# A change to a kernel

A Trainium2 kernel in raw Bass. Each change is traced through the code before it is run; then its result is given, and at the end why.

## The inputs

From the reference program:

~~~python
D_MODEL = 1024
BATCH = 1
SEQ = 256
DEPTH = 1
CHUNK = 64
Q_BLOCK = 128
DSA_HEADS = 8
DSA_HEAD_DIM = D_MODEL // DSA_HEADS
IDX_HEADS = 8
IDX_DIM = 64
IDX_TOPK_MAX = 256
GLA_HEADS = 4
GLA_DK = D_MODEL // 2 // GLA_HEADS
GLA_DV = D_MODEL // GLA_HEADS
GATE_RANK = 16
GATE_TAU = 16.0
N_EXPERTS = 32
TOP_K = 4
D_FF = D_MODEL
SWIGLU_LIMIT = 7.0
SWIGLU_ALPHA = 1.702
EXPERT_BLOCK = 128
EPS = 1e-6
IN_SIZES = (DSA_HEADS * DSA_HEAD_DIM, DSA_HEADS * DSA_HEAD_DIM, DSA_HEADS * DSA_HEAD_DIM,
            IDX_HEADS * IDX_DIM, IDX_DIM, IDX_HEADS,
            GLA_HEADS * GLA_DK, GLA_HEADS * GLA_DK, GLA_HEADS * GLA_DV, GLA_HEADS * GLA_DV,
            GATE_RANK, D_MODEL, D_MODEL)
IN_WIDTH = sum(IN_SIZES)
kernel_name = 'hybrid_dsa_gla_moe_adaln_block'
_drawn_inputs = setup_inputs
def setup_inputs(seed: int = 0) -> dict:
    key = jax.random.key(seed)
    ks = jax.random.split(key, 24)
    D = D_MODEL
    def nrm(k, shape, scale):
        return jax.random.normal(k, shape, jnp.float32) * scale
    return {
        'x': nrm(ks[0], (BATCH, SEQ, D), 1.0),
        'c': nrm(ks[1], (BATCH, D), 1.0),
        'w_ada': nrm(ks[2], (DEPTH, D, 6 * D), D ** -0.5),
        'b_ada': nrm(ks[3], (DEPTH, 6 * D), 0.02),
        'norm1_g': 1.0 + nrm(ks[4], (DEPTH, D), 0.02),
        'w_in': nrm(ks[5], (DEPTH, D, IN_WIDTH), D ** -0.5),
        'w_gate_lr': nrm(ks[6], (DEPTH, GATE_RANK, GLA_HEADS * GLA_DK), GATE_RANK ** -0.5),
        'b_gate': nrm(ks[7], (DEPTH, GLA_HEADS * GLA_DK), 0.1),
        'gla_norm_g': 1.0 + nrm(ks[8], (DEPTH, GLA_DV), 0.02),
        'w_branch_a': nrm(ks[9], (DEPTH, DSA_HEADS * DSA_HEAD_DIM, D), (DSA_HEADS * DSA_HEAD_DIM) ** -0.5),
        'w_branch_b': nrm(ks[10], (DEPTH, GLA_HEADS * GLA_DV, D), (GLA_HEADS * GLA_DV) ** -0.5),
        'w_out': nrm(ks[11], (DEPTH, D, D), D ** -0.5),
        'norm2_g': 1.0 + nrm(ks[12], (DEPTH, D), 0.02),
        'router_w': nrm(ks[13], (DEPTH, D, N_EXPERTS), D ** -0.5),
        'router_b': nrm(ks[14], (DEPTH, N_EXPERTS), 0.01),
        'w_gate_up': nrm(ks[15], (DEPTH, N_EXPERTS, D, 2 * D_FF), D ** -0.5),
        'b_gate_up': nrm(ks[16], (DEPTH, N_EXPERTS, 2 * D_FF), 0.02),
        'w_down': nrm(ks[17], (DEPTH, N_EXPERTS, D_FF, D), D_FF ** -0.5),
        'b_down': nrm(ks[18], (DEPTH, N_EXPERTS, D), 0.02),
        'final_g': 1.0 + nrm(ks[19], (D,), 0.02),
    }
def setup_inputs(seed=0):
    import zlib
    import numpy as np
    out = dict(_drawn_inputs(seed))
    spreads = {}
    factors = {'gla_norm_g': 3.889,
     'b_gate_up': 6.732,
     'b_down': 8.0,
     'final_g': 7.897,
     'router_b': 3.764}
    for name, (base, spread) in spreads.items():
        noise = np.random.default_rng([zlib.crc32(name.encode()), seed]).standard_normal(out[name].shape)
        drawn = base * np.exp(spread * noise) if base else spread * noise
        out[name] = __import__('jax').numpy.asarray(drawn.astype(out[name].dtype))
    for name, factor in factors.items():
        out[name] = (out[name] * factor).astype(out[name].dtype)
    return out
~~~

## The kernel

This version passes the check below. Parts that the changes do not touch are left out, as marked.

~~~python
import itertools
import math
from contextlib import ExitStack
import concourse.bass as bass
from concourse import mybir
F32 = mybir.dt.float32
I32 = mybir.dt.int32
BF16 = mybir.dt.bfloat16
ALU = mybir.AluOpType
ACT = mybir.ActivationFunctionType
AX = mybir.AxisListType
ds = bass.ds
P = 128
# ... lines 14 to 16 left out
GATE_TAU = 16.0
TOP_K = 4
# ... lines 19 to 24 left out
SLOTS = 64
PLAN = (
# ... lines 27 to 39 left out
    + [("gm2", "A"), ("gm3", "A"), ("ab2", "V"), ("wa0", "V"), ("wa1", "V"), ("ab3", "V")]
    + [("wa2", "V"), ("wa3", "V"), ("ab4", "V"), ("wb0", "V"), ("wb1", "V"), ("ab5", "V")]
    + [("wb2", "V"), ("wb3", "V"), ("ab6", "V"), ("wo0", "V"), ("wo2", "V"), ("ab7", "V"), ("wo1", "V"), ("wo3", "V")]
    + [("hh0", "A"), ("hh1", "A"), ("rp0", "A"), ("rl0", "V"), ("hh2", "A"), ("hh3", "A"), ("rp1", "A"), ("rl1", "V"), ("rt", "V"), ("te", "V"), ("wt", "A")]
)
# ... lines 45 to 51 stand in the diff
    + [("qi", 0, "qi1"), ("qa", 0, "qa1"), ("qa", 1, "qa3"), ("qb", 0, "qb1"), ("kb", 0, "kb1"), ("ka", 0, "ka1"),
       ("ka", 1, "ka3"), ("vb", 0, "vb1"), ("vb", 1, "vb3"), ("va", 0, "va1"), ("va", 1, "va3"), ("gb", 0, "gb1"),
       ("gb", 1, "gb3")]
    + [p for r, (kind, c) in enumerate((k, c) for k in ("ga", "gm", "wa", "wb") for c in range(2))
       for p in ((kind, c, f"{kind}{2 * c + 1}"), ("ada", 4 + r, f"sum{r}"))]
    + [("wo", 0, "wo1"), ("wo", 1, "wo3")]
)
PIECE_NO = {(kind, c): n for n, (kind, c, _) in enumerate(PIECES)}
def hybrid_block(nc, x, c, w_ada, b_ada, norm1_g, w_in, w_gate_lr, b_gate, gla_norm_g, w_branch_a, w_branch_b, w_out,
                 norm2_g, router_w, router_b, w_gate_up, b_gate_up, w_down, b_down, final_g, out):
    _, T, D = x.shape
    TT, KT = T // P, D // P
    H = D // P
    IH = 8
    GH = 4
    DV = D // GH
    NCH = T // CHUNK
    RANK = w_gate_lr.shape[1]
    E = w_gate_up.shape[1]
    MAXB = E + T * TOP_K // SLOTS
    NP2 = 4
    assert TT == 2 and KT == 8 and D // GH // 2 == P and w_gate_lr.shape[2] == GH * P and E == 32
    sizes = dict(qa=D, ka=D, va=D, qi=IH * IDX_DIM, ki=IDX_DIM, wi=IH, qb=GH * P, kb=GH * P, vb=D, gb=D, lr=RANK, ga=D, gm=D)
# ... lines 75 to 83 left out
    with ExitStack() as ctx:
        KB = 1024
        base = 16512
        def sb(name, at_kb, shape, dt=F32):
            return nc.alloc_sbuf_tensor_at(name, shape, dt, offset=base + int(at_kb * KB))
        def sem(name):
            return ctx.enter_context(nc.semaphore(name))
        piece = [sb(f"piece{i}", 16 * i, [P, KT, 512]) for i in range(NP2)]
        gu_slot = [sb(f"gu_slot{j}", 8 * j, [P, 2048]) for j in range(8)]
        dn_slot = [sb(f"dn_slot{j}", 64 + 8 * j, [P, 2, D]) for j in range(4)]
        bd = sb("bd", 96, [E, D])
        bias3 = sb("bias3", 100, [3 * E, 2 * D], BF16)
        vb = sb("vb", 64, [P, TT, D])
# ... lines 97 to 101 left out
        S = [None, sb("S1", 72, [P, GH * DV]), sb("S2", 84, [P, GH * DV]), sb("S3", 92, [P, GH * DV])]
# ... lines 103 to 109 left out
        xs = sb("xs", 104, [P, TT, D])
# ... lines 111 to 143 left out
        fgb = sb("fgb", 190, [P, D])
        ident = sb("ident", 194, [P, P])
        ones = sb("ones", 194.5, [P, P])
        inv32 = sb("inv32", 195, [P, P])
        stack = sb("stack", 197.0, [P, 32])
        before = sb("before", 195.5, [P, P])
# ... lines 150 to 179 left out
        rs = small("rs", [P, 8])
        rt_a = small("rt_a", [P, 8])
        rt_b = small("rt_b", [P, 8])
# ... lines 183 to 186 left out
        chosen = sb("chosen", 185.5, [P, TT, E])
        eexp = sb("eexp", 185.75, [P, TT, E])
        wts = sb("wts", 186, [P, TT, E])
        slot_id = sb("slot_id", 186.25, [P, TT, E])
        blocks = sb("blocks", 186.5, [P, E])
        blk_t = sb("blk_t", 186.75, [P, E])
        cum = sb("cum", 187, [P, E])
# ... lines 194 to 200 stand in the diff
        rpart = sb("rpart", 152, [P, T])
        eof = small("eof", [1, MAXB + 1])
        need_w = small("need_w", [1, MAXB + 1])
        table_e = small("table_e", [1, MAXB + 1], I32)
        table_w = small("table_w", [1, MAXB + 1], I32)
# ... lines 206 to 208 left out
        expert_no = small("expert_no", [3 * E, 1])
        of_block = small("of_block", [3 * E, MAXB + 1])
        primer = small("primer", [P, 14])
        usedf = small("usedf", [1, E])
        iota = small("iota", [P, SLOTS])
# ... lines 214 to 219 stand in the diff
        sig = sb("sig", 134, [P, 512])
        ucl = sb("ucl", 136, [P, 512])
        act_t = sb("act_t", 138, [P, 512])
        actT = sb("actT", 140, [P, 4, P])
        ysb = sb("ysb", 142, [P, 512])
        sel = sb("sel", 144, [P, TT, SLOTS])
        selw = sb("selw", 144.5, [P, TT, 2, SLOTS])
        selwT = sb("selwT", 145.5, [P, T])
        wT = sb("wT", 147, [E, T])
        esel = sb("esel", 148, [3 * E, SLOTS], BF16)
        final = sb("final", 0, [P, TT, D])
# ... lines 231 to 238 stand in the diff
        piece_in = [sem(f"piece_in{i}") for i in range(NP2)]
        x_in, wsm_in, wgl_in, late_in = (sem(n) for n in ("x_in", "wsm_in", "wgl_in", "late_in"))
        param_in, param_full, param_out = (sem(n) for n in ("param_in", "param_full", "param_out"))
        g2_in, fg_in, brow_in = sem("g2_in"), sem("fg_in"), sem("brow_in")
        modq_ready = sem("modq_ready")
        pool_step, dve_step, act_step = sem("pool_step"), sem("dve_step"), sem("act_step")
        consts_ready = sem("consts_ready")
        gain1_ready = sem("gain1_ready")
        csig_ready, silc_ready, xss_ready, xvar_ready, xroot_ready, xn_ready = (
            sem(n) for n in ("csig_ready", "silc_ready", "xss_ready", "xvar_ready", "xroot_ready", "xn_ready"))
        softp_ready, gsum_ready, gexp_ready, gdiff_ready, gdec_ready, kd_ready = (
            sem(n) for n in ("softp_ready", "gsum_ready", "gexp_ready", "gdiff_ready", "gdec_ready", "kd_ready"))
        rel_used, at_masked, s_ready = sem("rel_used"), sem("at_masked"), sem("s_ready")
        nmx_ready, exp_ready, prob_ready, gsig_ready = sem("nmx_ready"), sem("exp_ready"), sem("prob_ready"), sem("gsig_ready")
        oss_ready, ovar_ready, oroot_ready, yb_ready = (sem(n) for n in ("oss_ready", "ovar_ready", "oroot_ready", "yb_ready"))
        merged_ready, x2_ready, x2ss_ready, x2var_ready, x2root_ready, h2_ready = (
            sem(n) for n in ("merged_ready", "x2_ready", "x2ss_ready", "x2var_ready", "x2root_ready", "h2_ready"))
        eofc_ready = sem("eofc_ready")
        rneg_ready, rexp_ready, chosen_ready, wts_ready, tables_ready = (
            sem(n) for n in ("rneg_ready", "rexp_ready", "chosen_ready", "wts_ready", "tables_ready"))
        gu_in = [sem(f"gu_in{j}") for j in range(8)]
        dn_in = [sem(f"dn_in{j}") for j in range(4)]
        bgu_in, bd_in = sem("bgu_in"), sem("bd_in")
# ... lines 262 to 268 stand in the diff
        gu_full, gcl_ready, ucl_ready, sig_ready, gs_ready, act_ready = (
# ... lines 270 to 276 stand in the diff
        def tile(name):
            return bank[NUMBER[name] % 8]
        def wait_tile(eng, name):
            eng.wait_ge(tile_full, NUMBER[name] + 1)
        def wait_read(eng, name):
# ... lines 282 to 285 left out
        def wait_out(eng, name):
            eng.wait_ge(out_act if TAKER[name] == "A" else out_dve, OUT_COUNT[name])
        class Steps:
            def __init__(self, eng, own):
                self.eng, self.own, self.count, self.last = eng, own, {}, None
            def __call__(self, ins, signal=None):
# ... lines 292 to 294 left out
                self.last = (signal, self.count[signal.name])
            def settle(self):
                self.eng.wait_ge(*self.last)
        block = ctx.enter_context(nc.Block())
        @block.sync
        def _(sp):
            def load_expert_piece(e, j):
                if j < 8:
                    sp.dma_start(gu_slot[j][:], w_gate_up[0, e, j * P:(j + 1) * P, :] if isinstance(e, int) else
                                 w_gate_up[0, ds(e, 1), j * P:(j + 1) * P, :].rearrange("a p n -> p (a n)")).then_inc(gu_in[j], 16)
                else:
                    i = j - 8
                    rows = slice(2 * i * P, 2 * (i + 1) * P)
                    sp.dma_start(dn_slot[i][:].rearrange("p r n -> p (r n)"),
                                 w_down[0, e, rows, :].rearrange("(p r) n -> p (r n)", r=2) if isinstance(e, int) else
                                 w_down[0, ds(e, 1), rows, :].rearrange("a (p r) n -> p (a r n)", r=2)).then_inc(dn_in[i], 16)
            for n, (kind, i, last) in enumerate(PIECES):
                if n >= NP2:
                    wait_read(sp, PIECES[n - NP2][2])
                sp.dma_start(piece[n % NP2][:], piece_source(kind, i)).then_inc(piece_in[n % NP2], 16)
                if n == 3:
                    sp.dma_start(wsm[:, :, 0:96], columns(w_in, col["ki"], 96)).then_inc(wsm_in, 16)
                    sp.dma_start(wsm[:, :, 96:P], columns(w_in, col["lr"], 32)).then_inc(wsm_in, 16)
                if n == 4:
                    sp.dma_start(wgl[:], w_gate_lr[0]).then_inc(wgl_in, 16)
                if n == 7:
                    sp.dma_start(gng[:], gla_norm_g[0:1, :].to_broadcast([P, DV])).then_inc(late_in, 16)
                    sp.dma_start(wr[:], router_w[0].rearrange("(k p) n -> p k n", p=P)).then_inc(late_in, 16)
                    sp.dma_start(rb[:], router_b[0:1, :]).then_inc(late_in, 16)
                if kind in ("wa", "wb"):
                    wait_tile(sp, "o3")
                    load_expert_piece(0, 8 + 2 * (kind == "wb") + i)
            for j in range(8):
                user = [last for n, (_, _, last) in enumerate(PIECES) if n % NP2 == j // 2][-1]
                wait_read(sp, user)
                load_expert_piece(0, j)
            sp.wait_ge(tables_ready, 1)
            with sp.Fori(1, E) as e:
                free = sp.value_load(table_used[0:1, ds(e, 1)], min_val=1, max_val=MAXB + 1)
                for j in range(12):
                    here, used = (gu_in[j], gu_used[j]) if j < 8 else (dn_in[j - 8], (dn_used + [y_full])[j - 8])
                    sp.wait_ge(here, 16 * e)
# ... lines 337 to 345 stand in the diff
        def _(pool):
            step = Steps(pool, pool_step)
            step(nc.gpsimd.memset(ident[:], 0.0))
            step(nc.gpsimd.memset(ones[:], 1.0))
            step(nc.gpsimd.memset(inv32[:], 1.0 / 32))
            step(nc.gpsimd.memset(stack[:], 0.0))
            step(nc.gpsimd.iota(iota[:], [[1, SLOTS]], base=0, channel_multiplier=0, allow_small_or_imprecise_dtypes=True))
            step.settle()
            step(nc.gpsimd.affine_select(out=ident[:], in_=ident[:], compare_op=ALU.not_equal, fill=1.0, base=0,
                                         pattern=[[-1, P]], channel_multiplier=1))
            for q in range(4):
                v = stack[32 * q:32 * q + 32, :]
                step.settle()
                step(nc.gpsimd.affine_select(out=v, in_=v, compare_op=ALU.not_equal, fill=1.0, base=0,
                                             pattern=[[-1, 32]], channel_multiplier=1))
            step.settle()
            step(nc.gpsimd.affine_select(out=before[:], in_=ones[:], compare_op=ALU.is_gt, fill=0.0, base=0,
                                         pattern=[[1, P]], channel_multiplier=-1))
            step(nc.gpsimd.memset(reset[:], 1.0))
            step.settle()
# ... lines 366 to 372 left out
            pool.dma_start(sc2g[:], norm2_g[0:1, :].to_broadcast([P, D])).then_inc(g2_in, 16)
            for part, dst in ((2, gt1), (3, sh2), (5, gt2), (4, fgb)):
                pool.dma_start(dst[:], b_ada[0:1, part * D:(part + 1) * D].to_broadcast([P, D])).then_inc(brow_in, 16)
# ... lines 376 to 378 left out
            pool.dma_start(bd[:], b_down[0]).then_inc(bd_in, 16)
            wait_out(pool, "ab5")
            pool.dma_start(fgb[:], final_g.rearrange("(a n) -> a n", a=1).to_broadcast([P, D])).then_inc(fg_in, 16)
            step(nc.gpsimd.iota(steps8[:], [[SLOTS, T // SLOTS]], base=0, channel_multiplier=0,
                                allow_small_or_imprecise_dtypes=True))
            step.settle()
            step(nc.gpsimd.memset(steps8[:, 0:1], -1.0))
            for i in range(3):
                step(nc.gpsimd.iota(expert_no[E * i:E * (i + 1), :], [[0, 1]], base=0, channel_multiplier=1,
                                    allow_small_or_imprecise_dtypes=True))
                step.settle()
            step(nc.gpsimd.iota(number[:], [[0, 1]], base=0, channel_multiplier=1,
                                allow_small_or_imprecise_dtypes=True), numbers_ready)
            wait_out(pool, "ab7")
            pool.wait_ge(h2_ready, 4)
            for q in range(2):
                step.settle()
                step(nc.gpsimd.tensor_copy(gt2q[64 * q:64 * q + 64, :], gt2[64 * q:64 * q + 64, 512 * q:512 * q + 512]), gate_ready)
# ... lines 397 to 408 stand in the diff
            A = nc.scalar.activation
            act.dma_start(param_rows[0:KT, :], c[0].rearrange("(k p) -> k p", p=P)).then_inc(param_in, 16)
            act.dma_start(param_rows[KT:3 * KT, :], b_ada[0, 0:2 * D].rearrange("(k p) -> k p", p=P)).then_inc(param_in, 16)
            act.dma_start(param_rows[3 * KT:4 * KT, :], norm1_g[0].rearrange("(k p) -> k p", p=P)).then_inc(param_in, 16)
            act.dma_start(param_rows[4 * KT:4 * KT + GH, :], b_gate[0].rearrange("(h p) -> h p", p=P)).then_inc(param_in, 16)
            act.dma_start(xs[:], x[0].rearrange("(t p) n -> p t n", p=P)).then_inc(x_in, 16)
            def take(name, *ops):
                wait_tile(act, name)
                for n, (o, i, f, kw) in enumerate(ops):
# ... lines 418 to 423 left out
            step(A(params[:], bank[7][:, 0:4 * KT + GH], ACT.Copy), param_out)
            step.settle()
            step(A(csig[:], ccol, ACT.Sigmoid), csig_ready)
            act.wait_ge(x_in, 16)
            for t in range(TT):
                step(A(xn[:, t, :], xs[:, t, :], ACT.Square, accum_out=sq[:, t:t + 1]), xss_ready)
            act.wait_ge(xvar_ready, 1)
            step(A(root[:, 0:TT], sqe[:, 0:TT], ACT.Sqrt), xroot_ready)
            for i in range(4):
                take(f"ada{i}", (modp[i][:], tile(f"ada{i}")[:], ACT.Copy, {}))
            act.wait_ge(gain1_ready, 1)
            take("xT1", *[(hT[:, k, 0:P], tile("xT1")[:, (k % 4) * P:(k % 4 + 1) * P], ACT.Identity,
                           dict(scale=gain1[:, k:k + 1], bias=shift1[:, k:k + 1])) for k in range(4, 8)])
            take("small", (kiT[0:64, :], tile("small")[0:64, 0:T], ACT.Copy, {}),
                 (kiT[64:P, :], tile("small")[0:64, 0:T], ACT.Copy, {}),
                 (wiT[:], tile("small")[64:64 + IH, 0:T], ACT.Copy, dict(scale=float(IH) ** -0.5)),
                 (lrT[:], tile("small")[96:96 + RANK, 0:T], ACT.Copy, {}))
            for i in range(2):
                take(f"qi{i}", (qiT[:, 2 * i:2 * i + 2, :].rearrange("p a b -> p (a b)"), tile(f"qi{i}")[:], ACT.Copy,
                                dict(scale=IDX_DIM ** -0.5)))
            take("wi", (wis[:].rearrange("p t h -> p (t h)"), tile("wi")[:, 0:TT * IH], ACT.Copy, {}))
# ... lines 445 to 447 left out
            step.settle()
            step(A(softp[:], z[:], ACT.Abs))
            step.settle()
            step(A(softp[:], softp[:], ACT.Exp, scale=-1.0))
            step.settle()
            step(A(softp[:], softp[:], ACT.Ln, bias=1.0), softp_ready)
            def take_qk(dst, kind, i):
                take(f"{kind}{i}", (dst[:, 2 * i:2 * i + 2, :].rearrange("p a b -> p (a b)"), tile(f"{kind}{i}")[:], ACT.Copy, {}))
# ... lines 456 to 471 left out
            step(A(decay[:].rearrange("p h n -> p (h n)"), gsum[:].rearrange("p h n -> p (h n)"), ACT.Exp,
                   scale=1.0 / GATE_TAU), gdec_ready)
# ... lines 474 to 519 left out
            for i in range(4):
                wait_tile(act, f"o{i}")
                for j in range(2):
                    step(A(ojunk[:], tile(f"o{i}")[:, j * DV:(j + 1) * DV], ACT.Square,
                           accum_out=sq[:, 2 * i + j:2 * i + j + 1]), oss_ready)
# ... lines 525 to 554 left out
            def take_partial(t):
                take(f"rp{t}", (rpart[:, t * P:(t + 1) * P], tile(f"rp{t}")[:, 0:P], ACT.Copy, {}))
# ... lines 557 to 568 left out
            step(A(warm[:, 1:2], ident[:, 0:1], ACT.Exp))
            for t in range(TT):
                act.wait_ge(rneg_ready, t + 1)
                step(A(eexp[:, t, :], lg[:, t, 0:E], ACT.Exp, bias=nr8[:, t:t + 1]), rexp_ready)
            act.wait_ge(gath_full, 1)
            step(A(gx[:], x_bank[:], ACT.Copy), gx_out)
            act.wait_ge(gxT_full, 1)
            step(A(xg[:].rearrange("p j s -> p (j s)"), x_bank[:], ACT.Copy), xg_out)
            take("wt", (wT[:], tile("wt")[0:E, 0:T], ACT.Copy, {}))
            act.wait_ge(tables_ready, 1)
            nb = act.value_load(table_n[0:1, 0:1], min_val=1, max_val=MAXB)
            with act.Fori(0, nb) as g:
                g1_ = act.snap(g + 1)
                g2_ = act.snap(g + 2)
                act.wait_ge(gu_full, g1_)
                A(sig[:], gu_bank[0][:], ACT.Sigmoid, scale=ALPHA).then_inc(sig_ready, 1)
                act.wait_ge(gath_full, g2_)
                A(gx[:], x_bank[:], ACT.Copy).then_inc(gx_out, 1)
                act.wait_ge(actT_full, g1_)
                A(actT[:].rearrange("p c s -> p (c s)"), a_bank[:], ACT.Copy).then_inc(actT_out, 1)
                act.wait_ge(gxT_full, g2_)
                A(xg[:].rearrange("p j s -> p (j s)"), x_bank[:], ACT.Copy).then_inc(xg_out, 1)
                act.wait_ge(selwT_full, g1_)
                act.wait_ge(sc_full, g1_)
                A(selwT[:], gu_bank[1][:, 0:T], ACT.Copy).then_inc(selw_out, 1)
            step(A(warm[:, 0:1], ident[:, 0:1], ACT.Sqrt))
            for t in range(TT):
                for q in range(2):
                    act.wait_ge(add_done, 2 * t + q + 1)
                    step.settle()
                    step(A(junk2[:, 0:512], xs[:, t, 512 * q:512 * q + 512], ACT.Square, accum_out=sq[:, 2 * q + t:2 * q + t + 1]),
                         fss_ready)
# ... lines 601 to 609 stand in the diff
            step = Steps(dve, dve_step)
            def chain(ins, signal=None):
                step(ins, signal)
                step.settle()
            def inverse_root(n, count, seen, var_ready, root_ready, first=0, done=None):
                c_ = slice(first, first + n)
                dve.wait_ge(*seen)
                chain(V.tensor_scalar(sqe[:, c_], sq[:, c_], 1.0 / count, EPS, ALU.mult, ALU.add), var_ready)
                dve.wait_ge(root_ready, 1 if n > 1 else first + 1)
                chain(V.reciprocal(rt_a[:, c_], root[:, c_]))
                chain(V.tensor_tensor(rt_b[:, c_], rt_a[:, c_], rt_a[:, c_], ALU.mult))
                chain(V.tensor_tensor(rt_b[:, c_], rt_b[:, c_], sqe[:, c_], ALU.mult))
                chain(V.tensor_scalar(rt_b[:, c_], rt_b[:, c_], -0.5, 1.5, ALU.mult, ALU.add))
                chain(V.tensor_tensor(rs[:, c_], rt_a[:, c_], rt_b[:, c_], ALU.mult), done)
# ... lines 624 to 626 left out
            inverse_root(TT, D, (xss_ready, TT), xvar_ready, xroot_ready)
            for t in range(TT):
                step(V.tensor_scalar(xn[:, t, :], xs[:, t, :], rs[:, t:t + 1], None, ALU.mult), xn_ready)
            chain(V.tensor_scalar(bcol[:, KT:2 * KT], bcol[:, KT:2 * KT], 1.0, None, ALU.add))
            wait_tile(dve, "colA")
            step(V.tensor_tensor(shift1[:], tile("colA")[:, 0:KT], bcol[:, 0:KT], ALU.add))
            chain(V.tensor_tensor(gain1[:, 0:4], tile("colA")[:, KT:KT + 4], bcol[:, KT:KT + 4], ALU.add), out_dve)
            chain(V.tensor_tensor(gain1[:, 0:4], gain1[:, 0:4], g1[:, 0:4], ALU.mult))
            def take_xT(i):
                t, half = divmod(i, 2)
                wait_tile(dve, f"xT{i}")
                for j in range(4):
                    k = 4 * half + j
                    step(V.tensor_scalar(hT[:, k, t * P:(t + 1) * P], tile(f"xT{i}")[:, j * P:(j + 1) * P],
                                         gain1[:, k:k + 1], shift1[:, k:k + 1], ALU.mult, ALU.add), out_dve if j == 3 else None)
# ... lines 642 to 644 left out
            chain(V.tensor_tensor(gain1[:, 4:8], tile("colB")[:, 0:4], bcol[:, KT + 4:2 * KT], ALU.add), out_dve)
# ... lines 646 to 650 left out
            chain(V.tensor_tensor_scan(G[:], reset[:], z[:], 0.0, ALU.mult, ALU.add))
# ... lines 652 to 769 left out
            def take_sum(r):
                cols_ = slice(512 * (r % 2), 512 * (r % 2) + 512)
# ... lines 772 to 789 left out
            def take_wo(i):
# ... lines 791 to 795 left out
                cols_ = slice(512 * cc, 512 * cc + 512)
                step(V.tensor_tensor(h2[:, t, cols_], xv, sc2g[:, cols_], ALU.mult))
            def second_norm(t):
# ... lines 799 to 801 left out
                for half in range(2):
                    cols_ = slice(512 * half, 512 * half + 512)
                    step(V.scalar_tensor_tensor(h2[:, t, cols_], h2[:, t, cols_], rs[:, t:t + 1], sh2[:, cols_],
                                                ALU.mult, ALU.add), h2_ready)
            def weigh(r):
# ... lines 807 to 812 left out
                for k in range(1, KT):
                    chain(V.scalar_tensor_tensor(dst[:], w[:, k, :], csig[:, k:k + 1], dst[:], ALU.mult, ALU.add),
# ... lines 815 to 821 left out
            chain(V.tensor_scalar(bgu[:, D:2 * D], bgu[:, D:2 * D], 1.0, None, ALU.add))
# ... lines 823 to 849 left out
            second_norm(0)
            take_wo(1)
            take_wo(3)
            second_norm(1)
            for n, s_ in enumerate(gu_used + dn_used + [y_full]):
# ... lines 855 to 860 stand in the diff
                chain(V.tensor_copy(lg[:, t, 0:E], tile(f"rl{t}")[:, 0:E]), out_dve)
                chain(V.max(r8[:, t, :], lg[:, t, 0:E]))
                step(V.tensor_scalar(nr8[:, t:t + 1], r8[:, t, 0:1], -1.0, None, ALU.mult), rneg_ready)
                chain(V.memset(r8[:, t, TOP_K:8], PAD))
                chain(V.match_replace(lgw[:, t, :], r8[:, t, :], lg[:, t, :], GONE))
                step(V.tensor_scalar(chosen[:, t, :], lgw[:, t, 0:E], GONE, None, ALU.is_equal), chosen_ready)
            wait_tile(dve, "rt")
            for t in range(TT):
                step(V.scalar_tensor_tensor(first_slot[:, t:t + 1], tile("rt")[:, t * E:t * E + 1], 1.0, chosen[:, t, 0:1],
                                            ALU.add, ALU.mult))
            step.settle()
            for t in range(TT):
                ins = V.tensor_scalar(sel[:, t, :], iota[:], 1.0, first_slot[:, t:t + 1], ALU.add, ALU.is_equal)
            ins.then_inc(sel_ready, 1)
            counts = tile("rt")[:, TT * E:TT * E + E]
            dve.wait_ge(numbers_ready, 1)
            chain(V.tensor_tensor(over[:], counts.unsqueeze(2).to_broadcast([P, E, T // SLOTS]),
                                  steps8[:].unsqueeze(1).to_broadcast([P, E, T // SLOTS]), ALU.is_gt))
            chain(V.tensor_reduce(blocks[:], over[:], AX.X, ALU.add))
            chain(V.tensor_tensor_scan(cum[:], ones[:, 0:E], blocks[:], 0.0, ALU.mult, ALU.add))
            chain(V.tensor_scalar(le[:], cum[0:MAXB + 1, :], number[0:MAXB + 1, :], None, ALU.is_le))
# ... lines 882 to 899 stand in the diff
            step(V.tensor_copy(table_e[:], eof[:]))
            step(V.tensor_scalar(need_w[:], eof[:], 16.0, 16.0, ALU.mult, ALU.add))
            chain(V.tensor_scalar(usedf[:], cumx[0:1, :], 1.0, None, ALU.add))
# ... lines 903 to 915 stand in the diff
                ins.then_inc(selw_ready, 1)
            select_weights(0, slice(0, 1))
            dve.wait_ge(gate_ready, 3)
            nb = dve.value_load(table_n[0:1, 0:1], min_val=1, max_val=MAXB)
            with dve.Fori(0, nb) as g:
                g1_ = dve.snap(g + 1)
                e = dve.value_load(table_e[0:1, ds(g + 1, 1)], min_val=0, max_val=E - 1)
                dve.wait_ge(gath_full, g1_)
                dve.wait_ge(selw_ready, g1_)
                V.tensor_scalar(iota[:], iota[:], float(SLOTS), None, ALU.add).then_inc(iota_ready, 1)
                dve.wait_ge(iota_ready, g1_)
                select(e)
                dve.wait_ge(gu_full, g1_)
                V.tensor_scalar(ucl[:], gu_bank[1][:], LIMIT + 1.0, 1.0 - LIMIT, ALU.min, ALU.max).then_inc(ucl_ready, 1)
                dve.wait_ge(sig_ready, g1_)
                V.scalar_tensor_tensor(gcl[:], gu_bank[0][:], LIMIT, sig[:], ALU.min, ALU.mult).then_inc(gs_ready, 1)
                dve.wait_ge(gs_ready, g1_)
                V.scalar_tensor_tensor(act_t[:], gcl[:], GATE_MOST, ucl[:], ALU.min, ALU.mult).then_inc(act_ready, 1)
                dve.wait_ge(selwT_full, g1_)
# ... lines 935 to 951 stand in the diff
            filled = [0]
            def begin(name):
                assert PLAN[filled[0]][0] == name, (PLAN[filled[0]][0], name)
                if filled[0] >= 8:
                    wait_out(pe, PLAN[filled[0] - 8][0])
                filled[0] += 1
                return tile(name)
            def full(ins):
                ins.then_inc(tile_full, 1)
# ... lines 961 to 964 left out
            def modulation_part(name, a):
                w = arrived("ada", a)
                ps = begin(name)
                for r in range(2):
                    for q in range(4):
                        k = 4 * r + q
                        ins = M(ps[32 * q:32 * q + 32, :], silc[:, k, :], w[:, k, :], start=(r == 0), stop=(r == 1),
                                tile_position=(0, 32 * q))
                full(ins)
            def by_feature(kind, c, src):
                w = arrived(kind, c)
                for j in range(2):
                    ps = begin(f"{kind}{2 * c + j}")
                    for f in range(2):
                        for k in range(KT):
                            a = (2 * j + f) * P
                            ins = M(ps[:, f * T:(f + 1) * T], w[:, k, a:a + P], src[:, k, :], start=(k == 0), stop=(k == KT - 1))
                    full(ins)
            def by_token(kind, c, src):
                w = arrived(kind, c)
                for t in range(TT):
                    ps = begin(f"{kind}{2 * c + t}")
                    for k in range(KT):
                        ins = M(ps[:], src[:, k, t * P:(t + 1) * P], w[:, k, :], start=(k == 0), stop=(k == KT - 1))
                    full(ins)
            def transposes(name, src, t, half):
                ps = begin(name)
                for j in range(4):
                    a = (4 * half + j) * P
                    ins = nc.tensor.transpose(ps[:, j * P:(j + 1) * P], src[:, t, a:a + P], ident[:])
                full(ins)
            pe.wait_ge(consts_ready, 1)
            pe.wait_ge(param_in, 64)
            nc.tensor.transpose(bank[7][:, 0:4 * KT + GH], param_rows[:], ident[0:4 * KT + GH, 0:4 * KT + GH]).then_inc(param_full, 1)
# ... lines 999 to 1173 left out
            def add_parts(r):
                ps = begin(f"ab{r}")
                pe.wait_ge(modq_ready, r + 1)
                full(M(ps[:], ones[:], modq[r % 2][:], start=True, stop=True))
# ... lines 1178 to 1191 left out
            for t in range(TT):
                for c in range(2):
                    w = arrived("wo", c)
                    ps = begin(f"wo{2 * c + t}")
                    for k in range(KT):
                        ins = M(ps[:], mergedT[:, k, t * P:(t + 1) * P], w[:, k, :], start=(k == 0), stop=(k == KT - 1))
                    full(ins)
# ... lines 1199 to 1201 left out
            for t in range(TT):
# ... lines 1203 to 1205 left out
                ps = begin(f"rp{t}")
                for r in range(2):
                    wait_out(pe, f"hh{2 * t + r}")
                    for q in range(4):
                        k = 4 * r + q
                        ins = M(ps[32 * q:32 * q + 32, 0:P], wr[:, k, :], h2T[:, k, t * P:(t + 1) * P], start=(r == 0), stop=(r == 1))
                full(ins)
                ps = begin(f"rl{t}")
                M(ps[:, 0:E], ones[0:1, :], rb[:], start=True, stop=False)
                wait_out(pe, f"rp{t}")
                full(M(ps[:, 0:E], rpart[:, t * P:(t + 1) * P], stack[:], start=False, stop=True))
            ps = begin("rt")
            pe.wait_ge(chosen_ready, 1)
            M(ps[:, 0:E], before[:], chosen[:, 0, :], start=True, stop=True)
            M(ps[:, E:3 * E], ones[:], chosen[:, 0:1, :].to_broadcast([P, 2, E]), start=True, stop=False)
# ... lines 1221 to 1228 stand in the diff
                        if also is not None and t == 0 and q == 0:
                            ins.then_inc(also, 1)
                ins.then_inc(gath_full, 1)
            def gather_transposes(into):
                for j in range(4):
# ... lines 1234 to 1243 stand in the diff
            pe.wait_ge(wts_ready, TT)
            for t in range(TT):
                ins = nc.tensor.transpose(ps[0:E, t * P:(t + 1) * P], wts[:, t, :], ident[:])
            full(ins)
            def scatter(t, last=False):
                for q in range(2):
# ... lines 1250 to 1270 stand in the diff
                    for u in range(2):
                        for q in range(2):
                            cols_ = slice(1024 * u + 512 * q, 1024 * u + 512 * q + 512)
                            ins = M(gu_bank[u][64 * q:64 * q + 64, :], xg[:, k % 4, 64 * (k // 4):64 * (k // 4) + 64],
                                    gu_slot[k][:, cols_], start=(k == 0), stop=(k == KT - 1))
                    ins.then_inc(gu_used[k] if k < KT - 1 else gu_full, 1)
                    if k == 0:
                        for u in range(2):
                            for q in range(2):
                                cols_ = slice(1024 * u + 512 * q, 1024 * u + 512 * q + 512)
                                M(gu_bank[u][64 * q:64 * q + 64, :], esel[:], bias3[:, cols_], start=False, stop=False)
                pe.wait_ge(sel_ready, g2_)
                gather(x_bank, gu_used[KT - 1])
# ... lines 1284 to 1289 stand in the diff
                pe.wait_ge(act_ready, g1_)
                for j in range(4):
                    ins = nc.tensor.transpose(a_bank[:, j * P:(j + 1) * P], act_t[:].rearrange("p (i m r) -> p i r m", i=2, r=2)[:, j // 2, j % 2, :], ident[:])
                ins.then_inc(actT_full, 1)
                pe.wait_ge(gx_out, g2_)
                gather_transposes(x_bank)
                scatter(1).then_inc(sc_full, 1)
                pe.wait_ge(actT_out, g1_)
                for f in range(KT):
                    if f % 2 == 0:
                        pe.wait_ge(dn_in[f // 2], landed)
                    for q in range(2):
                        ins = M(a_bank[64 * q:64 * q + 64, :], actT[:, f % 4, 64 * (f // 4):64 * (f // 4) + 64],
# ... lines 1303 to 1312 stand in the diff
    import numpy as np
    import concourse.bacc as bacc
    from concourse.bass_utils import run_bass_kernel_spmd
    nc = bacc.Bacc("TRN2", target_bir_lowering=False, num_devices=1)
    arrays, args = {}, []
# ... lines 1318 to 1325 left out
~~~

## The check

Each version is built for the chip and then run in the instruction-level simulator with its race detector on. The run must end, and the outputs must be finite and agree with the reference within bounds. A version can fail by a data race, a semaphore race, a deadlock, NaN or inf, wrong values, a read of memory that it has not written, or a refusal by the build. The simulator fills memory that was never written with NaN and refuses most reads of bytes that still belong to an earlier tile.

## Change 1, to the kernel above

~~~diff
--- before.py
+++ after.py
@@ -45,7 +45,7 @@
 NUMBER = {name: n for n, (name, _) in enumerate(PLAN)}
 TAKER = dict(PLAN)
 FIRST = ["ada0", "ada1", "ada2", "colA", "xT0", "xT2", "ada3", "colB", "xT1", "xT3"]
-TAKEN = [(name, TAKER[name]) for name in FIRST] + PLAN[10:]
+TAKEN = [(name, TAKER[name]) for name in FIRST] + PLAN[10:-3] + [(name, TAKER[name]) for name in ("te", "rt", "wt")]
 OUT_COUNT = {name: 1 + sum(1 for _, w in TAKEN[:n] if w == who) for n, (name, who) in enumerate(TAKEN)}
 PIECES = (
     [("ada", i, f"ada{i}") for i in range(4)]
@@ -194,7 +194,7 @@
         cumx = sb("cumx", 187.25, [P, E])
         le = sb("le", 187.5, [MAXB + 1, E])
         eofc = sb("eofc", 187.75, [MAXB + 1, 1])
-        eofw = sb("eofw", 149, [MAXB + 1, 3 * E])
+        eofw = sb("eofw", 149.5, [MAXB + 1, 3 * E])
         first_slot = small("first_slot", [P, TT])
         steps8 = small("steps8", [P, T // SLOTS])
         over = sb("over", 188.25, [P, E, T // SLOTS])
@@ -214,6 +214,8 @@
         warm = small("warm", [P, 2])
         param_rows = sb("param_rows", 144, [4 * KT + GH, P])
         gt2q = sb("gt2q", 176, [P, 512])
+        weighed = sb("weighed", 140, [P, D])
+        zrow = sb("zrow", 148.25, [1, 512], BF16)
         xg = sb("xg", 128, [P, 4, P])
         gx = sb("gx", 130, [P, 512])
         gcl = sb("gcl", 132, [P, 512])
@@ -231,8 +233,8 @@
         junk2 = sb("junk2", 132, [P, D])
         bank = [ctx.enter_context(nc.psum_tensor(f"bank{i}", [P, 512], F32)) for i in range(8)]
         sum_bank = [[bank[6], bank[7]], [bank[0], bank[1]]]
-        gu_bank = [bank[4], bank[5]]
-        x_bank, a_bank = bank[2], bank[3]
+        gu_bank = [bank[4], bank[3]]
+        x_bank, a_bank = bank[2], bank[5]
         tile_full = sem("tile_full")
         out_act = sem("out_act")
         out_dve = sem("out_dve")
@@ -262,7 +264,7 @@
         gu_used = [sem(f"gu_used{j}") for j in range(8)]
         dn_used = [sem(f"dn_used{j}") for j in range(3)]
         bias3_ready = sem("bias3_ready")
-        gate_ready, final_ready, scaled_act, scaled_dve = (sem(n) for n in ("gate_ready", "final_ready", "scaled_act", "scaled_dve"))
+        gate_ready, esel_ready, scaled_act, scaled_dve = (sem(n) for n in ("gate_ready", "esel_ready", "scaled_act", "scaled_dve"))
         sel_ready, gath_full, gx_out, gxT_full, xg_out = (
             sem(n) for n in ("sel_ready", "gath_full", "gx_out", "gxT_full", "xg_out"))
         selw_ready, selwT_full, selw_out = sem("selw_ready"), sem("selwT_full"), sem("selw_out")
@@ -270,7 +272,7 @@
             sem(n) for n in ("gu_full", "gcl_ready", "ucl_ready", "sig_ready", "gs_ready", "act_ready"))
         actT_full, actT_out, y_full, y_out, sc_full = (
             sem(n) for n in ("actT_full", "actT_out", "y_full", "y_out", "sc_full"))
-        numbers_ready = sem("numbers_ready")
+        numbers_ready, zrow_ready = sem("numbers_ready"), sem("zrow_ready")
         iota_ready, add_done, last_full = sem("iota_ready"), sem("add_done"), sem("last_full")
         fss_ready, fvar_ready, froot_ready, rs_ready, stored = (
             sem(n) for n in ("fss_ready", "fvar_ready", "froot_ready", "rs_ready", "stored"))
@@ -337,9 +339,9 @@
                     sp.wait_ge(used, free)
                     load_expert_piece(e, j)
             for t in range(TT):
-                for q, scaled in enumerate((scaled_dve, scaled_act)):
+                for q in range(2):
                     cols_ = slice(512 * q, 512 * q + 512)
-                    sp.wait_ge(scaled, t + 1)
+                    sp.wait_ge(scaled_dve if t else scaled_act, q + 1)
                     sp.dma_start(out[0, t * P:(t + 1) * P, cols_], final[:, t, cols_]).then_inc(stored, 16)
             sp.wait_ge(stored, 32 * TT)
         @block.gpsimd
@@ -397,12 +399,6 @@
             pool.wait_ge(bd_in, 16)
             step.settle()
             step(nc.gpsimd.tensor_tensor(bd[:], bd[:], gt2[0:E, :], ALU.mult), gate_ready)
-            pool.wait_ge(fg_in, 16)
-            pool.wait_ge(gu_in[0], 16 * E)
-            for t in range(TT):
-                pool.wait_ge(add_done, 2 * t + 2)
-                step.settle()
-                step(nc.gpsimd.tensor_tensor(final[:, t, :], xs[:, t, :], fgb[:], ALU.mult), final_ready)
         @block.scalar
         def _(act):
             step = Steps(act, act_step)
@@ -601,9 +597,9 @@
             act.wait_ge(fvar_ready, 1)
             step(A(root[:, 0:TT], sqe[:, 0:TT], ACT.Sqrt), froot_ready)
             act.wait_ge(rs_ready, 1)
-            for t in range(TT):
-                act.wait_ge(final_ready, t + 1)
-                step(A(final[:, t, 512:D], final[:, t, 512:D], ACT.Copy, scale=rs[:, t:t + 1]), scaled_act)
+            for q in range(2):
+                cols_ = slice(512 * q, 512 * q + 512)
+                step(A(final[:, 0, cols_], weighed[:, cols_], ACT.Copy, scale=rs[:, 0:1]), scaled_act)
         @block.vector
         def _(dve):
             V = nc.vector
@@ -855,6 +851,7 @@
                 step(V.memset(primer[:, n:n + 1], 0.0), s_)
             step(V.memset(selwT[:], 0.0), selw_out)
             step(V.memset(ysb[:], 0.0), y_out)
+            step(V.memset(zrow[:], 0.0), zrow_ready)
             step(V.memset(lg[:, :, E:E + TOP_K], PAD))
             for t in range(TT):
                 wait_tile(dve, f"rl{t}")
@@ -882,18 +879,6 @@
             chain(V.tensor_reduce(eofc[:], le[:], AX.X, ALU.add))
             step(V.tensor_copy(eofw[:], eofc[:].to_broadcast([MAXB + 1, 3 * E])), eofc_ready)
             chain(V.tensor_tensor(cumx[:], cum[:], blocks[:], ALU.subtract))
-            for t in range(TT):
-                chain(V.scalar_tensor_tensor(slot_id[:, t, :], cumx[:], float(SLOTS), tile("rt")[:, t * E:(t + 1) * E],
-                                             ALU.mult, ALU.add), out_dve if t == 1 else None)
-                chain(V.scalar_tensor_tensor(slot_id[:, t, :], slot_id[:, t, :], 1.0, chosen[:, t, :], ALU.add, ALU.mult))
-                chain(V.tensor_scalar(slot_id[:, t, :], slot_id[:, t, :], -1.0, None, ALU.add))
-            for t in range(TT):
-                dve.wait_ge(rexp_ready, t + 1)
-                step.settle()
-                chain(V.scalar_tensor_tensor(wts[:, t, :], eexp[:, t, :], 1.0, chosen[:, t, :], ALU.mult, ALU.mult,
-                                             accum_out=rt_a[:, t:t + 1]))
-                chain(V.reciprocal(rt_b[:, t:t + 1], rt_a[:, t:t + 1]))
-                chain(V.tensor_scalar(wts[:, t, :], wts[:, t, :], rt_b[:, t:t + 1], None, ALU.mult), wts_ready)
             wait_tile(dve, "te")
             step(V.tensor_scalar(of_block[:], tile("te")[0:3 * E, 0:MAXB + 1], expert_no[:], None, ALU.is_equal))
             chain(V.tensor_scalar(eof[:], tile("te")[0:1, 0:MAXB + 1], float(E - 1), None, ALU.min), out_dve)
@@ -903,13 +888,27 @@
             step(V.tensor_copy(table_w[:], need_w[:]))
             step(V.tensor_copy(table_used[:], usedf[:]))
             chain(V.tensor_copy(table_n[:], cum[0:1, E - 1:E]), tables_ready)
+            step(V.tensor_scalar(esel[:], ones[0:3 * E, 0:SLOTS], of_block[:, 0:1], None, ALU.mult), esel_ready)
+            for t in range(TT):
+                chain(V.scalar_tensor_tensor(slot_id[:, t, :], cumx[:], float(SLOTS), tile("rt")[:, t * E:(t + 1) * E],
+                                             ALU.mult, ALU.add), out_dve if t == 1 else None)
+                chain(V.scalar_tensor_tensor(slot_id[:, t, :], slot_id[:, t, :], 1.0, chosen[:, t, :], ALU.add, ALU.mult))
+                chain(V.tensor_scalar(slot_id[:, t, :], slot_id[:, t, :], -1.0, None, ALU.add))
+            for t in range(TT):
+                dve.wait_ge(rexp_ready, t + 1)
+                step.settle()
+                chain(V.scalar_tensor_tensor(wts[:, t, :], eexp[:, t, :], 1.0, chosen[:, t, :], ALU.mult, ALU.mult,
+                                             accum_out=rt_a[:, t:t + 1]))
+                chain(V.reciprocal(rt_b[:, t:t + 1], rt_a[:, t:t + 1]))
+                chain(V.tensor_scalar(wts[:, t, :], wts[:, t, :], rt_b[:, t:t + 1], None, ALU.mult), wts_ready)
             def select(e):
                 for t in range(TT):
                     ins = V.tensor_scalar(sel[:, t, :], iota[:], slot_id[:, t, ds(e, 1)], None, ALU.is_equal)
                 ins.then_inc(sel_ready, 1)
             def select_weights(e, g):
                 one = slice(0, 1) if isinstance(e, int) else ds(e, 1)
-                V.tensor_scalar(esel[:], ones[0:3 * E, 0:SLOTS], of_block[:, g], None, ALU.mult)
+                if not isinstance(e, int):
+                    V.tensor_scalar(esel[:], ones[0:3 * E, 0:SLOTS], of_block[:, g], None, ALU.mult).then_inc(esel_ready, 1)
                 for t in range(TT):
                     ins = V.tensor_scalar(selw[:, t, :, :], iota[:].unsqueeze(1).to_broadcast([P, 2, SLOTS]),
                                           slot_id[:, t, one], wts[:, t, one], ALU.is_equal, ALU.mult)
@@ -935,17 +934,22 @@
                 select_weights(e, ds(g + 1, 1))
                 dve.wait_ge(y_full, dve.snap(g + 2))
                 V.tensor_tensor(ysb[:], a_bank[:], gt2q[:], ALU.mult).then_inc(y_out, 1)
+            dve.wait_ge(gu_in[0], 16 * E)
             for t in range(TT):
                 dve.wait_ge(last_full, t + 1)
                 for q in range(2):
                     cols_ = slice(512 * q, 512 * q + 512)
                     step(V.tensor_tensor(xs[:, t, cols_], sum_bank[t][q][:], xs[:, t, cols_], ALU.add), add_done)
+            dve.wait_ge(fg_in, 16)
+            dve.wait_ge(add_done, 2 * TT)
+            step(V.tensor_tensor(weighed[:], xs[:, 0, :], fgb[:], ALU.mult))
             dve.wait_ge(fss_ready, 2 * TT)
             chain(V.tensor_tensor(sq[:, 0:TT], sq[:, 0:TT], sq[:, TT:2 * TT], ALU.add))
             inverse_root(TT, D, (fss_ready, 2 * TT), fvar_ready, froot_ready, done=rs_ready)
-            for t in range(TT):
-                dve.wait_ge(final_ready, t + 1)
-                step(V.tensor_scalar(final[:, t, 0:512], final[:, t, 0:512], rs[:, t:t + 1], None, ALU.mult), scaled_dve)
+            for q in range(2):
+                cols_ = slice(512 * q, 512 * q + 512)
+                step(V.scalar_tensor_tensor(final[:, 1, cols_], xs[:, 1, cols_], rs[:, 1:2], fgb[:, cols_], ALU.mult, ALU.mult),
+                     scaled_dve)
         @block.tensor
         def _(pe):
             M = nc.tensor.matmul
@@ -1221,8 +1225,10 @@
             pe.wait_ge(chosen_ready, 2)
             M(ps[:, E:2 * E], before[:], chosen[:, 1, :], start=False, stop=False)
             full(M(ps[:, 2 * E:3 * E], ones[:], chosen[:, 1, :], start=False, stop=True))
-            def gather(into, also=None):
+            def gather(into, also=None, between=None):
                 for t in range(TT):
+                    if t == 1 and between is not None:
+                        between()
                     for q in range(2):
                         ins = M(into[64 * q:64 * q + 64, :], sel[:, t, :], h2[:, t, 512 * q:512 * q + 512],
                                 start=(t == 0), stop=(t == TT - 1))
@@ -1234,10 +1240,11 @@
                     ins = nc.tensor.transpose(into[:, j * P:(j + 1) * P], gx[:, j * P:(j + 1) * P], ident[:])
                 ins.then_inc(gxT_full, 1)
             pe.wait_ge(sel_ready, 1)
-            gather(x_bank)
-            ps = begin("te")
-            pe.wait_ge(eofc_ready, 1)
-            full(M(ps[0:3 * E, 0:MAXB + 1], eofw[:], ident[0:MAXB + 1, 0:MAXB + 1], start=True, stop=True))
+            def expert_of_block():
+                ps = begin("te")
+                pe.wait_ge(eofc_ready, 1)
+                full(M(ps[0:3 * E, 0:MAXB + 1], eofw[:], ident[0:MAXB + 1, 0:MAXB + 1], start=True, stop=True))
+            gather(x_bank, between=expert_of_block)
             pe.wait_ge(gx_out, 1)
             gather_transposes(x_bank)
             ps = begin("wt")
@@ -1250,21 +1257,24 @@
                     ins = M(sum_bank[t][q][:], selwT[64 * q:64 * q + 64, t * P:(t + 1) * P], ysb[64 * q:64 * q + 64, :],
                             start=False, stop=last)
                 return ins
-            pe.wait_ge(gate_ready, 3)
-            wait_out(pe, "wt")
-            for t in range(TT):
+            def bias_rows(t):
                 for q in range(2):
-                    M(sum_bank[t][q][:], wT[:, t * P:(t + 1) * P], bd[:, 512 * q:512 * q + 512], start=True, stop=False)
+                    M(sum_bank[t][q][:], wT[:, t * P:(t + 1) * P], bd[:, 512 * q:512 * q + 512], start=False, stop=False)
+            pe.wait_ge(zrow_ready, 1)
+            for t in range(TT):
+                for q in range(2):
+                    M(sum_bank[t][q][:], zrow[0:1, 0:P], zrow[:], start=True, stop=False)
             pe.wait_ge(bias3_ready, 1)
             pe.wait_ge(tables_ready, 1)
             nb = pe.value_load(table_n[0:1, 0:1], min_val=1, max_val=MAXB)
             wait_out(pe, "te")
+            wait_out(pe, "rt")
             with pe.Fori(0, nb) as g:
                 g1_ = pe.snap(g + 1)
                 g2_ = pe.snap(g + 2)
                 landed = pe.value_load(table_w[0:1, ds(g, 1)], min_val=16, max_val=16 * E)
                 pe.wait_ge(xg_out, g1_)
-                pe.wait_ge(selw_ready, g1_)
+                pe.wait_ge(esel_ready, g1_)
                 pe.wait_ge(selw_out, g1_)
                 for k in range(KT):
                     pe.wait_ge(gu_in[k], landed)
@@ -1284,6 +1294,7 @@
                 pe.wait_ge(y_out, g1_)
                 scatter(0)
                 pe.wait_ge(ucl_ready, g1_)
+                pe.wait_ge(selw_ready, g1_)
                 for t in range(TT):
                     ins = nc.tensor.transpose(gu_bank[1][:, t * P:(t + 1) * P], selw[:, t, :, :].rearrange("p a s -> p (a s)"), ident[:])
                 ins.then_inc(selwT_full, 1)
@@ -1303,10 +1314,14 @@
                                 dn_slot[f // 2][:, f % 2, 512 * q:512 * q + 512], start=(f == 0), stop=(f == KT - 1))
                     if f % 2 == 1:
                         ins.then_inc(dn_used[f // 2] if f < KT - 1 else y_full, 1)
+            pe.wait_ge(gate_ready, 3)
+            wait_out(pe, "wt")
+            bias_rows(0)
             pe.wait_ge(selw_out, pe.snap(nb + 1))
             pe.wait_ge(y_out, pe.snap(nb + 1))
-            for t in range(TT):
-                scatter(t, last=True).then_inc(last_full, 1)
+            scatter(0, last=True).then_inc(last_full, 1)
+            bias_rows(1)
+            scatter(1, last=True).then_inc(last_full, 1)
 _INS = ['x', 'c', 'w_ada', 'b_ada', 'norm1_g', 'w_in', 'w_gate_lr', 'b_gate', 'gla_norm_g', 'w_branch_a', 'w_branch_b',
         'w_out', 'norm2_g', 'router_w', 'router_b', 'w_gate_up', 'b_gate_up', 'w_down', 'b_down', 'final_g']
 def kernel(**inputs):
~~~

### Trace

1. Hunks in order.
   - `TAKEN` ends te, rt, wt, which changes `OUT_COUNT`.
   - `eofw` moves from 149 to 149.5.
   - New `weighed` at 140 and `zrow` (BF16) at 148.25.
   - `gu_bank[1]` becomes bank 3 and `a_bank` bank 5.
   - Semaphore `final_ready` becomes `esel_ready`; `zrow_ready` is new.
   - SP stores wait on `scaled_act` for t=0 and `scaled_dve` for t=1.
   - Pool loses the `final` product. ACT scales `weighed` into `final[:, 0]`.
   - DVE clears `zrow`. The `slot_id` and `wts` blocks move behind the tables, and the first `esel` is written alone.
   - The DVE tail computes `weighed` and `final[:, 1]`.
   - PE puts "te" inside the gather, opens the sum banks with `zrow`, and moves the bias rows after the loop. Waits on rt, `esel_ready` and `selw_ready` move or appear.

2. Take counts. DVE now executes `chain(V.tensor_scalar(eof[:], tile("te")...), out_dve)` first, then the `slot_id` op with `out_dve if t == 1`. The new list has te before rt, so `wait_out(pe, "te")` is met by the eof op and `wait_out(pe, "rt")` by the next increment. wt is the last ACT take and keeps its count. `begin` waits on the tile eight places earlier: hh0 for rt, hh1 for te, rp0 for wt. None of those counts moved.

3. Bank numbers. Part of `PLAN` is left out, so NUMBER cannot be summed. The tail order is rl0, hh2, hh3, rp1, rl1, rt, te, wt. The gather into bank 2 spans te and precedes wt, and the passing code kept rt readable across it. This fits rl1=2, rt=3, te=4, wt=5 and explains the swap, since bank 5 may now be unread at loop entry. The sum banks 6, 7, 0, 1 are then rl0, hh2, hh3, rp1. This placement is an inference.

4. Can the `zrow` opening write a bank still being read? rl0 is read by DVE into `lg`, before `sel_ready`, which PE awaited. hh2 and hh3 are awaited by `wait_out(pe, f"hh{2 * t + r}")`, and rp1 by `wait_out(pe, f"rp{t}")`. All four are drained.

5. Loop entry, trip 0. Bank 4 (te) and bank 3 (rt) are covered by the two `wait_out` lines. The last rt reads are the chained `slot_id` ops, with the increment on t=1. Bank 5 (wt) has no wait before the loop: could the `act_t` transposes overwrite it while ACT still copies `wT`? They wait `act_ready` 1, which follows DVE's wait on `sig_ready` 1. That is an ACT instruction behind `take("wt", ...)`. The Trainium skill's page "PSUM — Partial Sum Buffer" calls the ScalarE queue strict FIFO, so the copy finishes before `sig`. The chain closes this.

6. te inside the gather. At t=1, before q=0, PE waits `eofc_ready`, which DVE raises after `rt` and `sel_ready` without needing gather output. te's start=True is in another bank. The same PSUM page limits the clear to the written bank and quadrants, so the open group in bank 2 survives. DVE then waits te, writes the tables, `slot_id` and `wts`. PE waits `wts_ready` after `gx_out`, and ACT reached `gx` after the exps, which need only `rneg_ready`. No cycle.

7. Does the first `esel` read a settled `of_block`? `of_block` is a plain step on `dve_step`. `chain(V.tensor_scalar(usedf...))` waits a later `dve_step` value, so it is settled. `esel_ready` becomes 1. In trip g, DVE writes `esel` after `selwT_full` g+1, and PE raises that behind the `esel` matmuls of k=0. Trip 0 reads with count 1, trip 1 with 2, and trip nb-1 with nb; the final value nb+1 is not needed. `of_block` column nb ≤ 48 lies inside 49 columns.

8. `selw_ready` is now awaited just before its transposes. Trip 0 needs 1, from `select_weights(0, ...)`, which follows the last chained `wts`. The rewrite of `selw` waits `selwT_full` g+1. DVE still waits `gate_ready` 3 before using `gt2q`.

9. Sum banks. `zrow` is [1,512] BF16 zeros. The operands are [1,128] and [1,512], both BF16, K=1, writing all 128 partitions and 512 columns. start=True clears and then sets every bit, so later start=False products add. Scatter of trip 0 adds zeros from `selwT` and `ysb`. `bias_rows` is start=False, once per t, after `gate_ready` 3 and wt out. Each bank has exactly one opening and one bias product. Is `wT` (147 to 148) still whole after the loop? `selwT` ends at 146.5 and `esel` starts at 148. `bd` occupies 96 to 100, with `dn_slot` ending at 96 and `bias3` starting at 100. Both survive.

10. Addresses. `esel` is 128 bytes, 148 to 148.125. `zrow` is 148.25 to 149.25, which is why `eofw` (384 bytes) went to 149.5, ending at 149.875. `rpart` starts at 152. `zrow` is cleared earlier than `eofw` was first written, beside `selwT` and `ysb`. Whether an omitted buffer is live at 148.25 to 149.25, such as `h2T` or `wr`, is in lines left out. `h2T`, if 8 KiB, cannot sit over that range without crossing either `selwT` or `rpart`, both written while it is live.

11. PE tail. `scatter(0, last=True)` raises `last_full` 1, and DVE reads banks 6 and 7 while PE writes banks 0 and 1. Different banks do not collide. `last_full` 2 comes after `scatter(1)`, the last read of `ysb`.

12. `weighed` covers 140 to 144, over `actT` and `ysb`. DVE writes it after `last_full` 2. PE read `actT` before that, and ACT wrote it before `actT_out`, awaited by PE. The xs sums are settled by `dve.wait_ge(add_done, 2 * TT)`, and `fgb` by `fg_in` 16. ACT's squares only read xs and write `junk2` (132 to 136) and `sq`. ACT reads `weighed` after `rs_ready`, behind a chain that waited past `weighed`'s `dve_step`. That is ordered.

13. `final` lies over `gu_slot[0]`, 0 to 8. The removed Pool block carried `gu_in[0]` 16*E, `fg_in` and `add_done`. DVE now carries all three. Could waiting `gu_in[0]` earlier hang? SP's last load needs `gu_used` at most nb+1, which is primer plus nb trips, and PE supplies it without DVE's tail. `final[:, 0]` by ACT follows `rs_ready`, itself after that wait. PE's slot reads end before `last_full`.

14. Final operands. `scalar_tensor_tensor` takes xs, rs[:, 1:2] and `fgb`, all SBUF from partition 0, and rs is settled by `done=rs_ready`. The result is x·rs·g for t=1. For t=0 it is (x·g)·rs. `scaled_act` and `scaled_dve` each count 1 then 2, in column order, matching SP's `q + 1`.

15. Weighing. No step leaves an open fault. The riskiest new access is PE writing bank 5 in trip 0 without a direct wait on wt. It is closed by ACT order behind `take("wt")`, then `sig_ready` and `act_ready`. Residual doubt is the unseen PLAN numbering and the omitted buffers around 148 KiB. The forecast is a pass.

Verdict before the run: it passes the check (chance of passing: 86 in 100).

### Result

The version passed the check. It also gave the right result on a Trainium2 chip.

## Why change 1 passed

A near version failed with a data race:

~~~text
PsumBankConflict: PSUM bank conflict (core 0): PE WRITE(bank5) and the earlier Activation READ(bank5) both use PSUM bank 5, partitions 0-31, and nothing orders them: the earlier instruction is Activation instruction #131 and engine PE is only synchronized with Activation instructions through #130.
Prior Instruction I-744 : ACT Activation wait:S[tile_full]>=118 out=[dt.float32@wT_208_set:[[256, 32], [1, 256]]] in=[dt.float32@bank5_set:[[512, 32], [1, 256]], 0, 1, 0] func=ActivationFunctionType.Copy  update:S[out_act]++1
[cut]
~~~

From that version to this one (the hunks that bear on the fault; 3 others are left out):

~~~diff
--- before.py
+++ after.py
@@ -234,6 +234,6 @@
         bank = [ctx.enter_context(nc.psum_tensor(f"bank{i}", [P, 512], F32)) for i in range(8)]
         sum_bank = [[bank[6], bank[7]], [bank[0], bank[1]]]
-        gu_bank = [bank[4], bank[5]]
-        x_bank, a_bank = bank[2], bank[3]
+        gu_bank = [bank[4], bank[3]]
+        x_bank, a_bank = bank[2], bank[5]
         tile_full = sem("tile_full")
         out_act = sem("out_act")
@@ -1268,4 +1269,5 @@
             nb = pe.value_load(table_n[0:1, 0:1], min_val=1, max_val=MAXB)
             wait_out(pe, "te")
+            wait_out(pe, "rt")
             with pe.Fori(0, nb) as g:
                 g1_ = pe.snap(g + 1)
~~~

The change moves `wait_out(pe, "wt")` behind the loop, so nothing before trip 0 makes PE wait for ACT's copy of tile "wt" into `wT`. The near version's message prints `wait:S[tile_full]>=118` for that copy, so `NUMBER["wt"]` is 117 and the tile lies in bank 5. "rt" (115) is in bank 3 and "te" (116) in bank 4.

In the near version `gu_bank` was `[bank[4], bank[5]]`. PE was ordered with ACT only through #130, likely the `xg` copy just before `take("wt", ...)`, so the first gate/up matmuls (likely the unnamed PE write) could meet the read by #131, I-744.

Here `gu_bank = [bank[4], bank[3]]`, and `wait_out(pe, "te")` and `wait_out(pe, "rt")` cover both banks. Bank 5 becomes `a_bank`. Its first loop write is the `act_t` transposes behind `pe.wait_ge(act_ready, g1_)`. DVE raises `act_ready` only after `sig_ready`, which ACT raises with an instruction issued after the `wT` copy, and the PSUM page calls ScalarE's queue strict FIFO.

The deciding rule, that an engine's PSUM access must be ordered against another engine's access to the same bank and partitions, is in the message and on the PSUM page.

The trace in hindsight. The forecast was right. Step 5 decided it: bank 5 has no direct wait, and the chain from `sig_ready` to `act_ready` closes it. Step 3 inferred the banks with part of `PLAN` left out. The message's `tile_full` 118 confirms them: 117 mod 8 is 5 for "wt", hence 3 for "rt", 4 for "te", and 6, 7, 0, 1 for rl0, hh2, hh3, rp1. Step 10 rested on left-out lines and a guessed size for `h2T`. The simulator pass shows no clash near 148.25 KiB in that run, and the chip run gave the right result.

To carry over. When a wait that released a PSUM bank moves behind a loop, work out which tile holds each bank at loop entry. For the first write of each bank in trip 0, find a wait that reaches that tile's last read.
